# A change to a kernel

A Trainium2 kernel in Tile. Each change is traced through the code before it is run; then its result is given, and at the end why.

## The inputs

From the reference program:

~~~python
D_MODEL = 1024
BATCH = 1
SEQ = 2048
DEPTH = 1
DEC_BATCH = 8
DEC_SEQ = 8
PAST_LEN = 16384
PAGE_SIZE = 128
MIX_WIDTH = D_MODEL
RET_HEADS = 4
RET_DK = (MIX_WIDTH // 2) // RET_HEADS
RET_DV = RET_DK
RET_W = RET_HEADS * RET_DK
HG_HEADS = 4
HG_DK = (MIX_WIDTH - RET_W) // HG_HEADS
HG_DV = HG_DK
HG_W = HG_HEADS * HG_DK
IN_COLS = 4 * RET_W + 4 * HG_W
D_FF = 4 * D_MODEL
CHUNK = 64
ROPE_BASE = 10000.0
NORM_EPS = 1e-6
kernel_name = "retnet_hgrn2_parallel_heads_step"
_drawn_inputs = setup_inputs
def setup_inputs(seed: int = 0) -> dict:
    key = jax.random.key(seed)
    ks = jax.random.split(key, 16)
    f32 = jnp.float32
    nrm = lambda k, shape, s: jax.random.normal(k, shape, f32) * s
    return {
        "x_prompt": nrm(ks[0], (BATCH, SEQ, D_MODEL), 1.0),
        "x_sample": nrm(ks[1], (DEC_BATCH, DEC_SEQ, D_MODEL), 1.0),
        "state_ret": nrm(ks[2], (DEPTH, DEC_BATCH, RET_HEADS, RET_DK, RET_DV), 0.3),
        "state_hgrn": nrm(ks[3], (DEPTH, DEC_BATCH, HG_HEADS, HG_DK, HG_DV), 0.3),
        "norm_mix_w": 1.0 + nrm(ks[4], (DEPTH, D_MODEL), 0.02),
        "w_in": nrm(ks[5], (DEPTH, D_MODEL, IN_COLS), D_MODEL ** -0.5),
        "ret_norm_w": 1.0 + nrm(ks[6], (DEPTH, RET_DV), 0.02),
        "hgrn_norm_w": 1.0 + nrm(ks[7], (DEPTH, HG_DV), 0.02),
        "lb_logits": nrm(ks[8], (DEPTH + 1, HG_W), 0.5),
        "w_out": nrm(ks[9], (DEPTH, MIX_WIDTH, D_MODEL), MIX_WIDTH ** -0.5),
        "norm_ffn_w": 1.0 + nrm(ks[10], (DEPTH, D_MODEL), 0.02),
        "w_up": nrm(ks[11], (DEPTH, D_MODEL, D_FF), D_MODEL ** -0.5),
        "w_down": nrm(ks[12], (DEPTH, D_FF, D_MODEL), D_FF ** -0.5),
        "final_norm_w": 1.0 + nrm(ks[13], (D_MODEL,), 0.02),
    }
def setup_inputs(seed=0):
    import zlib
    import numpy as np
    out = dict(_drawn_inputs(seed))
    spreads = {}
    factors = {'ret_norm_w': 6.779, 'hgrn_norm_w': 6.822, 'norm_ffn_w': 3.486, 'final_norm_w': 2.737}
    for name, (base, spread) in spreads.items():
        noise = np.random.default_rng([zlib.crc32(name.encode()), seed]).standard_normal(out[name].shape)
        drawn = base * np.exp(spread * noise) if base else spread * noise
        out[name] = __import__('jax').numpy.asarray(drawn.astype(out[name].dtype))
    for name, factor in factors.items():
        out[name] = (out[name] * factor).astype(out[name].dtype)
    return out
~~~

## The kernel

This version passes the check below. Parts that the changes do not touch are left out, as marked.

~~~python
import heapq
from collections import deque
from contextlib import ExitStack
import numpy as np
import concourse.bass as bass
from concourse import mybir
F32 = mybir.dt.float32
F32R = mybir.dt.float32r
U8 = mybir.dt.uint8
AF = mybir.ActivationFunctionType
ALU = mybir.AluOpType
P = 128
D = 1024
KB = D // P
SEQ = 2048
NSEQ = 8
SLEN = 8
NS = NSEQ * SLEN
PAST = 16384
H = 4
DK = 128
FF = 4096
# ... lines 23 to 40 stand in the diff
HALF = WT // 2
NQ = FF // (4 * P)
NO = NQ // 2
PAIRS = ((5, 4), (0, 1), (7, 3))
NBP = len(PAIRS) * H
W_BP = 0
W_V = W_BP + 2 * NBP
W_O = W_V + 2 * H
W_UQ0 = W_O + 8
W_DQ0 = W_UQ0 + 4 * NQ
NW = W_DQ0 + 4 * NQ
SETS = [W_UQ0 + 4 * t for t in range(1, NQ)] + [W_DQ0 + 4 * t for t in range(NQ)]
SUMS = {1: (SETS[:3], 30, 180), 2: (SETS[3:7], 30, 130), 3: (SETS[7:], 30, 75)}
T_SUMS = {"T1": ("B12", ALU.subtract, "B11"), "T3": ("B22", ALU.subtract, "B12"), "T2": ("T3", ALU.add, "B11"),
          "T4": ("B21", ALU.subtract, "T2")}
QUARTER = {(0, 0): "B11", (0, 1): "B12", (1, 0): "B21", (1, 1): "B22"}
PLACE = PLACE_OF = {name: q for q, name in QUARTER.items()}
A_PLACE = {"A11": 0, "A12": 1, "A21": 2, "A22": 3}
PRODUCTS = (("A11", "B11"), ("S2", "T2"), ("A12", "B21"), ("S3", "T3"), ("S1", "T1"), ("A22", "T4"), ("S4", "B22"))
OCTET = (("A11", "B11", True, ("U",)), ("A12", "B21", False, ((0, 0),)), ("S1", "T1", True, ((1, 1),)),
         ("S4", "B22", False, ((0, 1),)), ("S3", "T3", True, ((1, 1),)), ("A22", "T4", False, ((1, 0),)),
         ("S2", "T2", True, ("U",)))
LAST_OCTET = (("A11", "B11", True, ("U", (0, 0))), ("S2", "T2", True, ("U",)), ("S1", "T1", True, ((1, 1),)),
              ("S4", "B22", False, ((0, 1),)), ("S3", "T3", True, ((1, 1),)), ("A22", "T4", False, ((1, 0),)),
              ("A12", "B21", True, ((0, 0),)))
STEPS = ((("B11",), ("B11",)), (("B21",), ("B21",)), (("B12",), ("+T1", "T1")), (("B22",), ("B22", "+T3")),
         ((), ("T3", "+T2")), ((), ("+T4", "T4")), ((), ("T2",)))
LAST_STEPS = ((("B11", "B12"), ("B11", "+T1")), (("B22",), ("+T3", "+T2", "T2")), ((), ("T1",)), ((), ("B22",)),
              (("B21",), ("T3",)), ((), ("+T4", "T4")), ((), ("B21",)))
N_ORDER = (0, 1, 4, 5, 2, 3, 6, 7)
C_ID = 0
C_RM = C_ID + P
C_RS = C_RM + H * P
C_GQ = C_RS + H * P
C_GS = C_GQ + H * P
C_KS = C_GS + H * NS
C_KSS = C_KS + H
C_SM = C_KSS + H
NCONST = C_SM + 4
V_MIX, V_FFN, V_FIN, V_RN, V_HN, V_LB = 0, 8, 16, 24, 25, 26
NVEC = V_LB + 2 * H
def in_groups(sample, prompt):
    out = []
    for ns, p0, n in GROUPS:
        out += [sample[:ns], prompt[p0:p0 + n]]
    return np.concatenate(out, 0)
def constants():
# ... lines 88 to 92 left out
    same = (s // SLEN == t // SLEN) & (s < NS) & (t < NS)
    for h, g in enumerate(GAM):
# ... lines 95 to 98 left out
        c[:, C_GS + h * NS:C_GS + (h + 1) * NS] = g ** (np.arange(NS) % SLEN + 1.0)
# ... lines 100 to 103 left out
    for i, w in enumerate(LEVELS + (1,)):
        lv = (s // (2 * w) == t // (2 * w)) & (s % (2 * w) < w) & (t % (2 * w) >= w)
        m[:, i] = lv
        m[:, NLV + i] = lv & (s < NS) & (t < NS) & (w < SLEN)
# ... lines 108 to 110 left out
    m[:, 2 * NLV - 1] = (s == t) & (s < NS)
# ... lines 112 to 120 left out
def lay_out_weights(w_in, w_out, w_up, w_down):
# ... lines 122 to 135 left out
    for ps in ((0, 1), (2, 3)):
        bl = [wo[kind, p, :, n] for n in N_ORDER for p in ps for kind in (1, 0)]
# ... lines 138 to 159 left out
class Kernel:
    def __init__(self, tc, I, O):
        self.tc, self.nc, self.I, self.O = tc, tc.nc, I, O
        self.agenda, self.n_at, self.now = [], 0, 0
    def at(self, when, fn, *a):
        heapq.heappush(self.agenda, (when, self.n_at, fn, a))
        self.n_at += 1
    def later(self, ticks, fn, *a):
        self.at(self.now + ticks, fn, *a)
    def tick(self):
        self.now += 1
        while self.agenda and self.agenda[0][0] <= self.now:
            _, _, fn, a = heapq.heappop(self.agenda)
            fn(*a)
    def flush(self):
        while self.agenda:
            when, _, fn, a = heapq.heappop(self.agenda)
            self.now = max(self.now, when)
            fn(*a)
    def get(self, dt=F32):
        return self.sl.tile([P, self.slab], dt, tag=self.tags[0], name="slab")
    def fetch(self, dst, src):
        i = self.nc.sync.dma_start(dst, src)
        if self.ordered:
            self.tc.keep_in_program_order(i)
    def load(self):
        return self.ld.tile([P, self.slab], F32, tag=self.tags[1], name="ld")
    def getr(self):
        return self.get(F32R)
# ... lines 189 to 196 stand in the diff
                self.plan_pair(kind, 3 * p + 1)
                if p in (0, H - 1):
                    self.plan_pair(kind, 3 * p + 2)
                self.units += [(kind, W_V + 2 * p + j) for j in range(2)]
            self.units += [(kind, W_O + j) for j in range(4 if i else 8)]
        self.n_first = len(self.units)
        self.sums = {}
        for g in range(NFG):
            self.units += [("kept", W_O + 4 + j) for j in range(4)]
            self.units += [("w", W_UQ0 + i) for i in range(4)]
            for t in range(1, NQ):
                self.units += [("x", W_UQ0 + 4 * t, name) for name, _ in PRODUCTS]
            for o in range(NO):
                for name, *_ in LAST_OCTET if o == NO - 1 else OCTET:
                    self.units += [("x", W_DQ0 + 4 * (2 * o + v), name) for v in range(2)]
    def plan_pair(self, kind, bp):
        self.units += [(kind, W_BP + 2 * bp + m) for m in range(2)]
    def raw_tile(self):
# ... lines 215 to 221 stand in the diff
        elif e[0] == "w":
            self.raws[j] = self.feed_raw()
            self.nc.sync.dma_start(self.raws[j], self.I["w"][e[1]])
        elif e[0] == "x":
            self.raws[j] = self.feed_raw()
            src = self.I["w"][e[1] + A_PLACE[e[2]]] if e[2][0] == "A" else self.sums[e[1:]]
            self.nc.sync.dma_start(self.raws[j], src)
    def plan_sums(self, sets, when, pace):
        nc, x = self.nc, {}
        def load(base):
            for name in ("A21", "A22", "A11", "A12"):
                x[name] = self.raw_tile()
                nc.sync.dma_start(x[name], self.I["w"][base + A_PLACE[name]])
        def total(base, name, into, a, op, b):
            nc.vector.tensor_tensor(out=x[into], in0=x[a], in1=x[b], op=op)
            kept = self.sums[base, name] = self.dp.tile([P, WT], F32, name=f"s{base}{name}")
            nc.sync.dma_start(kept, x[into])
        for k, base in enumerate(sets):
            t = when + pace * k
            self.later(t, load, base)
            for j, todo in enumerate((("S1", "A22", "A21", ALU.add, "A22"), ("S3", "A21", "A11", ALU.subtract, "A21"),
                                      ("S2", "A11", "A22", ALU.subtract, "A11"), ("S4", "A12", "A12", ALU.subtract, "A11"))):
                self.later(t + 40 + 6 * j, total, base, *todo)
    def feed_raw(self):
        return self.rp.tile([P, WT], F32, tag="fraw", name="raw", bufs=NFRAW)
    def unit(self, i):
        n, room = len(self.units), 6
        j = i
        while j < n and j <= i + self.ahead:
# ... lines 251 to 253 left out
            if j >= self.w_next:
                lead = 4 if j < self.n_first else 7
                while self.w_load < n and self.w_load <= j + lead and (self.feeding or self.w_load < self.n_first + 4):
# ... lines 257 to 263 left out
    def w_tile(self):
        return self.wp.tile([P, WT], F32R, tag="w", name="w", bufs=6)
    def full_unit(self, j, raw, ticks):
        hi, lo = self.wts[j] = self.w_tile(), self.w_tile()
        if j == 0:
            for cut in (slice(0, HALF), slice(HALF, WT)):
# ... lines 270 to 275 left out
    def issue(self, j):
        nc, e = self.nc, self.units[j]
        if e[0] == "kept":
            self.wts[j] = self.w_tile(), self.w_tile()
            for part, kept in zip(self.wts[j], self.kept[e[1]]):
                nc.sync.dma_start(part.bitcast(F32), kept)
        else:
            self.full_unit(j, self.raws.pop(j), 0 if j < 4 else 4)
    def later_part(self, j, ticks):
        if ticks:
            self.later(ticks, self.second_part, j)
# ... lines 287 to 292 left out
    def next_unit(self):
# ... lines 294 to 297 left out
        if e[0] == "keep":
            self.kept[e[1]] = [self.dp.tile([P, WT], F32, name=f"w{e[1]}{part}") for part in ("hi", "lo")]
            for part, kept in zip(r, self.kept[e[1]]):
                self.nc.sync.dma_start(kept, part.bitcast(F32))
# ... lines 302 to 304 left out
    def take(self, n):
        out = []
        for _ in range(n):
# ... lines 308 to 310 left out
            out.append(self.blocks.popleft())
        return out
    def proj(self, g, blocks, acts):
        if self.singles:
            out = [(self.bank()[:, :c1 - c0], c0, c1) for c0, c1 in g.pieces]
        else:
            pj = self.bank2()
            out = [(pj[:, i, :c1 - c0], c0, c1) for i, (c0, c1) in enumerate(g.pieces)]
        n = len(blocks)
        for j, ((wh, wl), (ah, al)) in enumerate(zip(blocks, acts)):
            for q, (w, a) in enumerate(((wh, ah), (wh, al), (wl, ah))):
                for ps, c0, c1 in out:
                    self.matmul(ps, w, a[:, c0:c1], start=j == 0 and q == 0, stop=j == n - 1 and q == 2)
        return out
    def cut(self, src, hi, lo, T, lag=0):
        self.nc.scalar.copy(hi[:, :T], src[:, :T])
        second = lambda: self.nc.vector.tensor_tensor(out=lo[:, :T], in0=src[:, :T], in1=hi.bitcast(F32)[:, :T], op=ALU.subtract)
        self.later(lag, second) if lag else second()
    def rsqrt(self, out, src, scratch, eps, n=1):
        self.nc.scalar.activation(scratch, src, AF.Ln, bias=eps, scale=1.0 / n)
        self.nc.scalar.activation(out, scratch, AF.Exp, scale=-0.5)
    def sigmoids(self, *todo):
        with self.soon():
            for out, src in todo:
                self.nc.scalar.activation(out, src, AF.Sigmoid)
            self.tc.keep_in_program_order(self.nc.scalar.preload_act_table_set("natural_log_exp_and_others"))
    def mm(self, cols=512):
        return self.pm.tile([P, 512], F32, tag="mm", name="mm")[:, :cols]
    def build(self):
        nc, tc, I = self.nc, self.tc, self.I
# ... lines 341 to 346 stand in the diff
            self.feeding = False
            self.ordered = True
            self.ahead = 2
            self.wts, self.second, self.kept = {}, {}, {}
            self.blocks = deque()
            self.mix_end = [0, 0]
            self.plan_stream()
            self.vec = cp.tile([P, NVEC], F32, name="vec")
            self.ones = cp.tile([P, P], F32, name="ones")
            self.ones_r = cp.tile([P, P], F32R, name="ones_r")
            nc.vector.memset(self.ones, 1.0)
            nc.vector.tensor_copy(self.ones_r, self.ones)
            eps = cp.tile([P, 2], F32, name="eps")
            nc.vector.memset(eps[:, 0:1], EPS)
# ... lines 361 to 378 stand in the diff
            g.pieces = [(0, g.T)] if g.T <= 512 else [(0, g.T // 2), (g.T // 2, g.T)]
            g.segs = [list(range(first)), list(range(first, nch))]
            gs.append(g)
        return gs
    def mixing_pools(self, ctx):
        tc = self.tc
        self.slab, self.tags = SLAB, ("slab", "ld")
        self.mp = ctx.enter_context(tc.tile_pool(name="mp", bufs=1))
        self.sl = ctx.enter_context(tc.tile_pool(name="sl", bufs=NSLAB))
        self.ld = ctx.enter_context(tc.tile_pool(name="ld", bufs=NLD))
        self.singles = True
        self.pj = ctx.enter_context(tc.tile_pool(name="pj", bufs=4, space=bass.MemoryType.PSUM))
        self.pm = ctx.enter_context(tc.tile_pool(name="pm", bufs=4, space=bass.MemoryType.PSUM))
    def feeding_pools(self, ctx):
        tc = self.tc
        self.singles = False
        self.slab, self.tags = FSLAB, ("fslab", "fld")
        self.sl = ctx.enter_context(tc.tile_pool(name="fsl", bufs=NFSLAB, reuse_waits="tile"))
        self.ld = ctx.enter_context(tc.tile_pool(name="fld", bufs=NFLD, reuse_waits="tile"))
        self.rp = ctx.enter_context(tc.tile_pool(name="rp", bufs=NFRAW, reuse_waits="tile"))
        self.feeding = True
        self.pj = ctx.enter_context(tc.tile_pool(name="pf", bufs=4, space=bass.MemoryType.PSUM, reuse_waits="tile"))
    def bank(self):
# ... lines 402 to 408 stand in the diff
        self.ident = con[:, C_ID:C_ID + P]
        nc.scalar.dma_start(self.vec, self.I["vec"])
        nc.scalar.preload_act_table_set("natural_log_exp_and_others")
        self.norm_start(gs[0])
        self.ahead = 5
        self.unit(0)
        self.reset = cp.tile([P, P + NS], F32, name="reset")
        nc.gpsimd.memset(self.reset, 1.0)
        nc.gpsimd.memset(self.reset[:, P:].rearrange("p (c t) -> p c t", t=SLEN)[:, :, 0:1], 0.0)
        self.S = cp.tile([P, 2 * H, P], F32, name="S")
        self.AT = [[cp.tile([P, 3, P], F32, name=f"AT{j}{i}") for i in range(2)] for j in range(2)]
        self.ATs = [cp.tile([P, P], F32, name=f"ATs{j}") for j in range(2)]
        for a in self.AT[0] + self.AT[1] + self.ATs:
            nc.gpsimd.memset(a, 0.0)
# ... lines 423 to 428 stand in the diff
                    self.next_unit()
# ... lines 430 to 447 stand in the diff
            self.out_proj(g)
            self.ffn(g, fs[i + 1] if i + 1 < NFG else None)
    def gather(self, g, dst, tiles):
        for m, to, at in g.sources:
            self.nc.sync.dma_start(dst[:, to], tiles(m)[:, at])
    def masks(self):
        self.fetch(self.msk.rearrange("p m t -> p (m t)"), self.I["msk"])
    def lower_bounds(self, cp):
        nc = self.nc
        l0, l1 = self.vec[:, V_LB:V_LB + H], self.vec[:, V_LB + H:V_LB + 2 * H]
        t = cp.tile([P, 6, H], F32, name="lbt")
        self.lb = cp.tile([P, H], F32, name="lb")
        self.a1 = cp.tile([P, H], F32, name="a1")
        self.na1 = cp.tile([P, H], F32, name="na1")
        mx, e0, e1, sm = t[:, 0], t[:, 1], t[:, 2], t[:, 3]
        nc.vector.tensor_tensor(out=mx, in0=l0, in1=l1, op=ALU.max)
        nc.vector.tensor_tensor(out=t[:, 4], in0=l0, in1=mx, op=ALU.subtract)
        nc.vector.tensor_tensor(out=t[:, 5], in0=l1, in1=mx, op=ALU.subtract)
        nc.scalar.activation(t[:, 1:3], t[:, 4:6], AF.Exp)
        nc.vector.tensor_tensor(out=sm, in0=e0, in1=e1, op=ALU.add)
        nc.vector.reciprocal(sm, sm)
        nc.vector.tensor_tensor(out=self.lb, in0=e0, in1=sm, op=ALU.mult)
        nc.vector.tensor_scalar(out=self.a1, in0=self.lb, scalar1=-1.0, scalar2=1.0, op0=ALU.mult, op1=ALU.add)
        nc.vector.tensor_scalar(out=self.na1, in0=self.a1, scalar1=-1.0, scalar2=None, op0=ALU.mult)
    def x_block(self, g, kb, start=False):
        s = self.get() if start else self.load()
        o = KB * g.off + kb * g.T
        self.fetch(s[:, :g.T], self.I["x"][:, o:o + g.T])
        return s
    def parts(self, src, n):
        t, half = self.getr(), self.slab // 2
        hi, lo = t[:, :n], t[:, half:half + n] if 2 * n <= self.slab else self.getr()[:, :n]
# ... lines 480 to 487 left out
    def both_sums(self, g, parts):
        out = []
        for (c0, c1), (hi, lo) in zip(g.pieces, parts):
            ps = self.mm(c1 - c0)
            self.column_sums(ps, hi, lo)
            out.append(ps)
        return out
    def add_square(self, g, acc, src, eng=None):
        nc, T = self.nc, g.T
# ... lines 497 to 502 left out
    def starts(self, g):
        g.h = []
        g.starts = ([0] if g.ns else []) + [g.ns + C * c for c in range(g.n // C)]
        g.part, g.od = {}, {}
    def tables(self, g):
        cs = self.I["cs"].rearrange("p (a t) -> p a t", a=2)
        g.cos, g.sin = self.get(), self.get()
        self.fetch(g.cos[:, :g.T], cs[:, 0, g.off:g.off + g.T])
        self.fetch(g.sin[:, :g.T], cs[:, 1, g.off:g.off + g.T])
    def norm_start(self, g):
        nc, T = self.nc, g.T
        self.starts(g)
        g.post, g.x = True, []
        for kb in range(KB):
            x, hi, lo = self.x_block(g, kb, True), self.getr(), self.getr()
# ... lines 518 to 524 left out
            g.h.append((hi, lo))
            g.x.append(x)
        part = [None, None]
        def square(kb):
            part[kb % 2] = self.add_square(g, part[kb % 2], g.x[kb], nc.vector)
        def both():
            g.sq = part[0]
            nc.vector.tensor_tensor(out=g.sq[:, :T], in0=g.sq[:, :T], in1=part[1][:, :T], op=ALU.add)
        def factor():
            g.rs, ln = self.get(), self.get()
            for c0, c1 in g.pieces:
                sl = slice(c0, c1)
# ... lines 537 to 539 left out
        for kb in range(KB):
            self.at(24 + 2 * kb, square, kb)
        self.at(24 + 2 * KB, both)
        self.later(0, self.tables, g)
        self.later(60, factor)
# ... lines 545 to 548 left out
    def norm_squares(self, g):
# ... lines 550 to 552 left out
            x["sum"] = self.add_square(g, x["sum"], self.x_block(g, kb), self.nc.vector)
        def split():
            x["parts"] = self.halves(g, x["sum"])
        def factor():
            g.rs, ln = self.get(), self.get()
            for (c0, c1), parts in zip(g.pieces, x["parts"]):
                ps = self.mm(c1 - c0)
                self.column_sums(ps, *parts)
                self.rsqrt(g.rs[:, c0:c1], ps, ln[:, c0:c1], self.eps, D)
        for kb in range(KB):
            self.later(4 + 4 * kb, square, kb)
        self.later(4 * KB + 12, split)
        self.later(4 * KB + 22, factor)
    def norm_apply(self, g):
        t = {}
        def load(kb):
            t[kb] = self.x_block(g, kb, True)
        self.plan_apply(g, t, load, 1, 9)
        self.later(2, self.tables, g)
    def plan_apply(self, g, t, load, start, pace):
        nc, T = self.nc, g.T
        h = g.h_next = {}
        def scale(kb):
            s = t[kb][:, :T]
            nc.vector.scalar_tensor_tensor(out=s, in0=s, scalar=self.vec[:, V_MIX + kb:V_MIX + kb + 1], in1=g.rs[:, :T],
                                           op0=ALU.mult, op1=ALU.mult)
            hi, lo = h[kb] = self.getr(), self.getr()
            nc.scalar.copy(hi[:, :T], s)
        def rest(kb):
            hi, lo = h[kb]
# ... lines 583 to 589 stand in the diff
        nc = self.nc
        if g.ns:
            g.qm = [self.get(), self.get()]
            for q in g.qm:
                nc.gpsimd.memset(q, 0.0)
        g.o, g.oc = {}, {}
        prev = None
        for p in range(H):
            b = {}
            gates = self.gates(g, p - 1, prev) if p > 1 else ()
            if p == H - 1 and nxt is not None:
                self.norm_squares(nxt)
            if p == 0 and not g.post:
                g.h = [g.h_next[kb] for kb in range(KB)]
                self.plan_sums(*SUMS[g.i])
            self.project(g, p, b, gates)
            self.mixer(g, p, b)
            if p == H - 1:
                self.load_heads(g, (0, 1))
            if p in (0, H - 1):
                self.open_gates(g, self.gates(g, p, b))
            if p == 0 and g.post:
                g.post, g.h = False, [g.h_next[kb] for kb in range(KB)]
            if p == H - 1:
                if nxt is not None:
                    self.norm_apply(nxt)
            self.values(g, p, b)
            prev = b
    def block(self, g):
        return self.proj(g, self.take(KB), g.h)
    def normed(self, g, pj):
        z = self.get()
        for ps, c0, c1 in pj:
            with self.soon():
# ... lines 624 to 628 left out
    def soon(self):
        return self.tc.high_priority(SOON)
# ... lines 631 to 648 left out
    def gated(self, g, todo):
        for b, key, col, z, sg in todo:
            q = b[key] = self.get()
            self.later(3, lambda q=q, z=z, sg=sg, col=col: self.nc.vector.scalar_tensor_tensor(
# ... lines 653 to 656 left out
    def project(self, g, p, b, gates=()):
        nc, T = self.nc, g.T
        start = p == 0 and g.post
        if start:
# ... lines 661 to 664 left out
            self.flush()
# ... lines 666 to 685 left out
        self.later(3, forget)
        self.later(3, lambda: nc.vector.tensor_tensor(out=hq[:, :T], in0=z[:, :T], in1=sgq[:, :T], op=ALU.mult))
        for i, key in enumerate(("rq", "rk")):
# ... lines 689 to 695 left out
            self.later(5, lambda q=q, xs=xs: nc.vector.tensor_tensor(out=q[:, :T], in0=q[:, :T], in1=xs[:, :T], op=ALU.add))
            b[key] = q
    def values(self, g, p, b):
# ... lines 699 to 701 left out
        for i0 in range(0, len(g.starts), 4):
            part = g.starts[i0:i0 + 4]
            pj = [self.bank() for _ in range(0, len(part), 2)]
            vs = [self.get() for _ in range(0, len(part), 2)]
            for i, s in enumerate(part):
                cut = slice(i % 2 * 256, i % 2 * 256 + 256)
                for kb in range(KB):
                    hh, hl = g.h[kb]
                    cols = slice((kb % 4) * 256, (kb % 4 + 1) * 256)
# ... lines 711 to 716 left out
                if g.ns and s == 0:
                    b["vs"], b["vrows"] = pair, v[:NS, :2 * P]
                else:
                    b["vc"].append(pair)
                if i % 2 or i == len(part) - 1:
                    with self.soon():
                        nc.scalar.copy(v[:, :cut.stop], pj[i // 2][:, :cut.stop])
    def sample_states(self, which, h):
        out = []
        src = self.I["ret_s"] if which == 0 else self.I["hg_s"]
        for i in range(2):
            s = self.load()
            self.nc.sync.dma_start(s[:, :512].rearrange("p (s v) -> p s v", v=P),
                                   src[4 * i:4 * i + 4, h].rearrange("s d v -> d s v"))
            out.append(s)
# ... lines 732 to 743 left out
    def sample_values(self, g, v):
        nc, out = self.nc, []
        for i in range(2):
            r, w = self.load(), self.getr()
# ... lines 748 to 751 left out
            out.append(w)
        return out
    def sample_keys(self, src, scale):
# ... lines 755 to 757 left out
        nc.scalar.copy(r[:, :192].rearrange("p (i n t) -> p i n t", i=2, n=3),
                       src[:, :NS].rearrange("p (i t) -> p i t", i=2).unsqueeze(2).to_broadcast([P, 2, 3, 32]))
        for i in range(2):
            nc.tensor.transpose(ps[:96, i * P:(i + 1) * P], r[:, 96 * i:96 * i + 96], self.ident)
        k, b = self.getr()[:96, :2 * P], slice(32, 64)
# ... lines 763 to 769 left out
    def sample_update(self, w, kt, s0, which, h, decay):
        nc = self.nc
        dst = self.O["ret_s"] if which == 0 else self.O["hg_s"]
        for i in range(2):
            vm = self.getr()
# ... lines 775 to 800 left out
    def mixer(self, g, p, b):
        nc, T, n0 = self.nc, g.T, g.ns
# ... lines 803 to 808 left out
        cols = [slice(n0 + C * c, n0 + C * (c + 1)) for c in range(n)]
        x = {}
        at = lambda t, fn, *a: self.at(t0 + t, fn, *a)
# ... lines 812 to 814 left out
        def scans():
# ... lines 816 to 819 left out
            if n0:
                nc.vector.tensor_tensor_scan(out=bb[:, :NS], data0=self.reset[:, P:], data1=lf[:, :NS], initial=0.0,
# ... lines 822 to 840 left out
        def kept(i, qk, sg):
# ... lines 842 to 855 left out
        def own_parts():
            x["own_hi"], x["own_lo"] = self.getr(), self.getr()
            self.cut(x["own"], x["own_hi"], x["own_lo"], T, 4)
        def own(sg):
# ... lines 860 to 864 left out
            if a < s0:
                nc.vector.copy_predicated(ATs[:, :NS], msk[:, 2 * NLV - 1, :NS], ps[:, :NS])
# ... lines 867 to 877 left out
        def next_to():
            ps = self.mm(T // 2)
            self.column_sums(ps, *x["next_parts"])
            if n0:
                nc.vector.copy_predicated(odd(ATs[:, :NS]), odd(msk[:, 2 * NLV - 2, :NS]), ps[:, :NS // 2])
# ... lines 883 to 907 left out
        def quad_parts():
            x["quad_hi"], x["quad_lo"] = self.getr(), self.getr()
            self.cut(x["quad"], x["quad_hi"], x["quad_lo"], T, 3)
        def quad(sg):
# ... lines 912 to 919 left out
            for j, i in ((0, LEVELS.index(2)), (1, 0)):
                if nb:
                    nc.vector.copy_predicated(second(ATs[:, :NS]), second(msk[:, NLV + i, :NS]), p4[:, :nb, :, j])
# ... lines 923 to 925 left out
        def level(i, sg):
# ... lines 927 to 931 left out
            else:
                kept(i, x["qk", w], sg)
# ... lines 934 to 948 left out
        def ret_queries():
            nc.vector.tensor_tensor(out=rq[:, n0:T].rearrange("p (c t) -> p c t", t=C), in0=rq[:, n0:T].rearrange("p (c t) -> p c t", t=C),
                                    in1=con[:, C_GQ + p * P:C_GQ + (p + 1) * P].unsqueeze(1).to_broadcast([P, n, C]), op=ALU.mult)
            if n0:
                nc.vector.tensor_tensor(out=rq[:, :NS], in0=rq[:, :NS], in1=con[:, C_GS + p * NS:C_GS + (p + 1) * NS], op=ALU.mult)
# ... lines 954 to 990 left out
        def sample_state(hd):
            last = x["eb"][:, :NS].rearrange("p (s j) -> p s j", j=SLEN)[:, :, SLEN - 1]
            self.sample_update(x["vw"], x["kth" if hd else "ktr", 2], x["s0", hd], hd, p, last if hd else GAM[p] ** SLEN)
        def outputs(i, c):
            first = g.p0 == 0 and c == 0
            a = self.seg_cols(g, g.segs[i])[0]
            for hd, S, qd, kt, am in heads():
                dst = x["po", i][hd][:, cols[c].start - a:cols[c].stop - a]
                nc.tensor.matmul(dst, b["vc"][c][hd], am(i, c), start=True, stop=first)
                if not first:
                    nc.tensor.matmul(dst, S, qd[:, cols[c]], start=False, stop=True)
        def states(c):
            first = g.p0 == 0 and c == 0
# ... lines 1004 to 1006 left out
            for hd, S, qd, kt, am in heads():
                psS = ps[:, hd * P:(hd + 1) * P]
                if first:
# ... lines 1010 to 1063 left out
            for c in seg:
                at(t + 6, outputs, i, c)
                at(t + chunk, states, c)
                t += chunk
            at(t + 1, gate, i, 0)
            at(t + 1, gate, i, 1)
            at(t + 15, lambda i=i: x["gate", i, 0]())
            at(t + 20, lambda i=i: x["gate", i, 1]())
            t += 4
        at(t + 21, self.spill, g, p)
        self.mix_end[p % 2] = t0 + t
    def gate_norm(self, g, po, a, e, gate, eps, o):
        nc = self.nc
        n = e - a
        sq, og = self.get(), self.get()
        nc.scalar.activation(sq[:, :n], po[:, :n], AF.Square)
        hi, lo = self.parts(sq[:, :n], n)
        nc.vector.tensor_tensor(out=og[:, :n], in0=po[:, :n], in1=gate[:, a:e], op=ALU.mult)
        def rest():
            ps = self.mm(n)
            self.column_sums(ps, hi, lo)
            self.rsqrt(sq[:, :n], ps, sq[:, :n], eps, DK)
            nc.vector.tensor_tensor(out=o[:, a:e], in0=og[:, :n], in1=sq[:, :n], op=ALU.mult)
        return rest
    def spill(self, g, p):
        for hd in range(2):
            g.od[p, hd] = self.dp.tile([P, g.T], F32, name=f"o{g.i}{p}{hd}")
            self.nc.sync.dma_start(g.od[p, hd], g.o[p][hd][:, :g.T])
    def load_heads(self, g, ps):
        for p in ps:
# ... lines 1094 to 1102 stand in the diff
    def pair(self, g, slab):
        return slab[:, :g.T].rearrange("p (i t) -> p i t", i=2)
    def matmul(self, out, w, a, **k):
        self.nc.tensor.matmul(out, w, a, **k)
        self.columns += a.shape[-1]
        while self.columns >= TICK:
            self.columns -= TICK
            self.tick()
    def out_part(self, g):
        acts = [a for p in (0, 1) for a in g.oc[p]]
        for n in N_ORDER:
            x = self.x_block(g, n)
            pj = self.proj(g, self.take(4), acts)
            for ps, c0, c1 in pj:
# ... lines 1117 to 1123 stand in the diff
        g.R, g.B, g.ops = [{}, {}], [{}, {}], [{}, {}]
        for n in N_ORDER:
            m, v, i = n // 4, n // 2 % 2, n % 2
            wf = self.vec[:, V_FFN + n:V_FFN + n + 1]
            part = self.load()
            self.gather(g, part, lambda m: m.part[n])
            pj = self.proj(g, self.take(4), acts)
            for h in range(2):
                name = QUARTER[m, h]
                if i == 0:
                    g.R[v][m, h], g.B[v][name] = self.get(), self.get()
                r = self.pair(g, g.R[v][m, h])[:, i]
                nc.vector.tensor_tensor(out=r, in0=pj[h][0], in1=part[:, h * T2:(h + 1) * T2], op=ALU.add)
                nc.scalar.activation(self.pair(g, g.B[v][name])[:, i], r, AF.Copy, scale=wf)
                if i:
                    hi, lo = self.halve(g, g.B[v], name, g.ops[v])
                    self.later(1 + 6 * v + 6 * h, hi)
                    self.later(8 + 6 * v + 6 * h, lo)
    def halve(self, g, B, name, out):
        def first():
            hi, lo = out[name] = self.getr(), self.getr()
            self.nc.scalar.copy(hi[:, :g.T], B[name][:, :g.T])
        def second():
            hi, lo = out[name]
            self.nc.vector.tensor_tensor(out=lo[:, :g.T], in0=B[name][:, :g.T], in1=hi.bitcast(F32)[:, :g.T],
                                         op=ALU.subtract)
        return first, second
    def block_sum(self, g, B, name):
        a, op, b = T_SUMS[name]
# ... lines 1153 to 1155 left out
    def plan_operands(self, g):
        t = 18
        for v in range(2):
            for name in ("T1", "T3", "T2", "T4"):
                self.later(t, self.block_sum, g, g.B[v], name)
                for d, fn in zip((4, 8), self.halve(g, g.B[v], name, g.ops[v])):
                    self.later(t + d, fn)
                t += 9
    def scale_residual(self, g):
        nc, T, T2 = self.nc, g.T, g.T // 2
# ... lines 1166 to 1184 left out
        for k, (h, v, m) in enumerate((h, v, m) for h in range(2) for v in range(2) for m in range(2)):
            self.later(110 + 20 * k, square, v, m, h)
            self.later(350 + 20 * k, scale, v, m, h)
        for h in range(2):
            self.later(280 + 10 * h, split, h)
            self.later(310 + 10 * h, mean, h)
    def pair_parts(self, g, s, more=None):
# ... lines 1192 to 1196 left out
        both = self.getr()
# ... lines 1198 to 1225 left out
    def up_quad(self, g):
# ... lines 1227 to 1229 left out
        for m in range(2):
# ... lines 1231 to 1235 left out
                        for j in range(2):
                            c = i * 512 + (2 * v + j) * P
                            for q, (a, b) in enumerate(((0, 0), (0, 1), (1, 0))):
                                for h in range(2):
                                    self.matmul(pjs[i][:, h], w[k][a][:, c:c + P],
                                                self.pair(g, g.ops[v][QUARTER[k, h]][b])[:, j],
                                                start=v == k == j == q == 0, stop=v == k == j == 1 and q == 2)
            for h in range(2):
                z[m, h] = self.load()
                for i in range(2):
                    nc.scalar.activation(self.pair(g, z[m, h])[:, i], pjs[i][:, h], AF.Relu)
                self.later(3 + 6 * h, square, (m, h), True)
    def up(self, g, t):
        nc, T, T2 = self.nc, g.T, g.T // 2
        b2 = lambda s: self.pair(g, s)
        todo = iter(PRODUCTS)
        def product(ps, first=True):
            _, op = next(todo)
            hi, lo = self.next_weight()
            for i in range(2):
                for kb in range(KB // 2):
                    ah, al = (b2(s)[:, kb % 2] for s in g.ops[kb // 2][op])
                    cols = slice(i * 512 + kb * P, i * 512 + (kb + 1) * P)
                    for j, (w, a) in enumerate(((hi, ah), (hi, al), (lo, ah))):
                        self.matmul(ps[i], w[:, cols], a, start=first and kb == 0 and j == 0,
                                    stop=kb == KB // 2 - 1 and j == 2, skip_group_check=not first)
        def bank2():
            return self.bank2()[:, :, :T2]
        def parts(ps):
            return [ps[:, i] for i in range(2)]
        def add(out, ps, s):
            nc.vector.tensor_tensor(out=b2(out), in0=ps, in1=b2(s), op=ALU.add)
        p1, u2, u3 = self.get(), self.get(), self.get()
        z = {}
        a = bank2()
        product(parts(a))
        nc.scalar.copy(b2(p1), a)
        b = bank2()
        product(parts(b))
        add(u2, b, p1)
        product(parts(a), first=False)
        z[0, 0] = self.load()
        nc.scalar.activation(b2(z[0, 0]), a, AF.Relu)
        d = bank2()
        product(parts(d))
        add(u3, d, u2)
        c = bank2()
        product(parts(c))
        z[1, 1] = self.load()
        add(z[1, 1], c, u3)
        product(parts(d), first=False)
        z[1, 0] = self.load()
        add(z[1, 0], d, u2)
        product(parts(c), first=False)
        z[0, 1] = self.load()
        add(z[0, 1], c, u2)
        square = self.squares(g, t, z)
        for k, q in enumerate(((0, 0), (1, 1), (1, 0), (0, 1))):
            self.later(2 + 6 * k, square, q, q == (0, 0))
    def plan_octets(self, g):
        plan, g.d = [], []
        for o in range(NO):
            B, d = [{}, {}], [{}, {}]
            g.d.append(d)
            def load(e, name, o=o, B=B):
                s = B[e][name] = self.get()
                self.nc.sync.dma_start(s[:, :g.T], g.u[2 * o + e][PLACE[name]])
            for loads, work in LAST_STEPS if o == NO - 1 else STEPS:
# ... lines 1304 to 1309 left out
                plan.append(([lambda e=e, n=n, load=load: load(e, n) for n in loads for e in range(2)], fns))
        return plan
    def plan_steps(self, plan, k, t, ticks):
        if k + 3 < len(plan):
            for j, fn in enumerate(plan[k + 3][0]):
                self.later(t + 1 + j, fn)
        if 0 <= k + 2 < len(plan):
            fns = plan[k + 2][1]
            for j, fn in enumerate(fns):
                self.later(t + 2 + (ticks - 2) * j // len(fns), fn)
    def down(self, g, plan, nxt):
        nc, T, T2 = self.nc, g.T, g.T // 2
# ... lines 1322 to 1331 left out
        for o in range(NO):
            last = o == NO - 1
            for A, B, first, into in LAST_OCTET if last else OCTET:
                self.plan_steps(plan, k, 0, 24)
                end = nxt is None and k == 7 * NO - 1
                if last and k % 7 == 3 and nxt is not None:
                    self.load_heads(nxt, (2, 3))
# ... lines 1339 to 1342 left out
                if first:
                    banks = [self.bank2()[:, :, :T2] for _ in range(2)]
                for v in range(2):
                    w = self.next_weight()
                    for i in range(2):
                        for e in range(2):
                            for f in range(2):
                                c = (2 * e + f) * 256 + i * P
                                for q, (a, b) in enumerate(((0, 0), (0, 1), (1, 0))):
                                    self.matmul(banks[v][:, i], w[a][:, c:c + P], self.pair(g, g.d[o][e][B][b])[:, f],
                                                start=first and e == f == q == 0, stop=e == f == 1 and q == 2,
                                                skip_group_check=not first)
# ... lines 1355 to 1360 left out
                if last and A == "S2":
                    for j, (q, v) in enumerate((q, v) for q in ((1, 1), (0, 1), (1, 0)) for v in range(2)):
                        self.later(3 + 6 * j, add_common, v, q)
                k += 1
    def ffn(self, g, nxt):
# ... lines 1366 to 1380 left out
        self.flush()
    def finish(self, g, hs=(0, 1), per=None):
        nc, T, T2 = self.nc, g.T, g.T // 2
# ... lines 1384 to 1405 left out
        pace, wait, gap, each = (3, 8, 6, 3) if per else (4, 8, 10, 5)
        t1 = 1 + pace * len(todo)
        for k, (np_, h) in enumerate(todo):
            self.later(1 + pace * k, square, np_, h)
            self.later(t1 + wait + gap + each * k, out, np_, h)
        for h in hs:
            self.later(t1 + 2 * h, split, h)
            self.later(t1 + wait + 2 * h, factor, h)
    def outputs(self, g, h):
        o = KB * g.off
# ... lines 1416 to 1422 left out
    def finish_last(self, g, h):
# ... lines 1424 to 1441 left out
        def sums(k):
            if k == n_sum:
                x["ps"] = self.bank2()[:, 0, :w]
                for j, part in enumerate(x["parts"]):
                    nc.tensor.matmul(x["ps"], self.ones_r, part, start=j == 0, stop=False)
# ... lines 1447 to 1455 left out
        for k in range(KB):
            self.later(when[k], square, k)
            if k >= n_sum:
                self.later(when[k] + (11 if k < KB - 1 else 5), sums, k)
        self.later(when[-1] + 10, outs)
def kernel(**inputs):
# ... lines 1462 to 1465 left out
    x = in_groups(a["x_sample"].reshape(NS, D), a["x_prompt"].reshape(SEQ, D))
    parts, off = [], 0
    for ns, p0, n in GROUPS:
        T = ns + n
        parts.append(x[off:off + T].T.reshape(KB, P, T).transpose(1, 0, 2).reshape(P, KB * T))
        off += T
# ... lines 1472 to 1495 left out
    I = {k: nc.dram_tensor(k, v.shape, mybir.dt.from_np(v.dtype), kind="ExternalInput").ap() for k, v in arrays.items()}
    O = {k: nc.dram_tensor(k, s, F32, kind="ExternalOutput").ap() for k, s in outs.items()}
# ... lines 1498 to 1502 left out
    T = NT // NFG
    y = y.reshape(P, NFG, KB, T).transpose(1, 3, 2, 0).reshape(NT, D)
    samples, prompts, off = [], [], 0
    for ns, p0, n in GROUPS:
        samples.append(y[off:off + ns])
        prompts.append(y[off + ns:off + ns + n])
        off += ns + n
# ... lines 1510 to 1517 left out
~~~

## The check

Each version is built for the chip and then run in the instruction-level simulator with its race detector on. The run must end, and the outputs must be finite and agree with the reference within bounds. A version can fail by a data race, a semaphore race, a deadlock, NaN or inf, wrong values, a read of memory that it has not written, or a refusal by the build. The simulator fills memory that was never written with NaN and refuses most reads of bytes that still belong to an earlier tile. Tile gives a tile its slot at its first write; tiles of one tag take their slots in the order in which the code first writes them, while other ready work may be reordered; a deadlock over slots is found when the kernel is built.

## Change 1, to the kernel above

~~~diff
--- before.py
+++ after.py
@@ -23,18 +23,19 @@
 EPS = 1e-6
 C = 128
 TICK = 704
+LEAD = 18
 SOON = None
 SLAB = 576
-NSLAB = 62
+NSLAB = 52
 NLD = 4
 FSLAB = 704
-NFSLAB = 44
+NFSLAB = 36
 NFLD = 4
 NRAW, NFRAW = 6, 16
 LEVELS = (64, 32, 16, 8, 4, 2)
 NLV = len(LEVELS) + 2
 GAM = [1.0 - 2.0 ** (-5.0 - h) for h in range(H)]
-GROUPS = ((0, 0, 512), (0, 512, 512), (0, 1024, 512), (NS, 1536, 512))
+GROUPS = ((0, 0, 512), (0, 512, 512), (NS, 1024, 512), (0, 1536, 512))
 NT = NS + SEQ
 NFG = 3
 WT = 1024
@@ -189,8 +190,10 @@
     def plan_stream(self):
         self.units = []
         for i in range(len(GROUPS)):
-            kind = "kept" if i else "keep"
             for p in range(H):
+                kind = ("keep" if i == 1 else "kept") if i else "w"
+                if p or i > 1:
+                    kind = "kept" if i else "keep"
                 if p > 1:
                     self.plan_pair(kind, 3 * p - 1)
                 self.plan_pair(kind, 3 * p)
@@ -215,7 +218,7 @@
         return self.mp.tile([P, WT], F32, tag="raw", name="raw", bufs=NRAW)
     def load_raw(self, j):
         e = self.units[j]
-        if e[0] == "keep":
+        if e[0] == "keep" or e[0] == "w" and not self.feeding:
             self.raws[j] = self.raw_tile()
             for cut in (slice(0, HALF), slice(HALF, WT)) if j == 0 else (slice(0, WT),):
                 self.fetch(self.raws[j][:, cut], self.I["w"][e[1]][:, cut])
@@ -341,6 +344,7 @@
         with ExitStack() as ctx:
             cp = ctx.enter_context(tc.tile_pool(name="cp", bufs=1))
             self.wp = ctx.enter_context(tc.tile_pool(name="wp", bufs=3))
+            self.oc = ctx.enter_context(tc.tile_pool(name="oc", bufs=8))
             self.dp = ctx.enter_context(tc.tile_pool(name="dp", bufs=1, space=bass.MemoryType.DRAM))
             self.w_next = self.w_load = self.w_use = 0
             self.columns, self.raws = 0, {}
@@ -361,18 +365,19 @@
             nc.vector.memset(eps[:, 1:2], EPS * DK)
             self.eps, self.eps_h = eps[:, 0:1], eps[:, 1:2]
             gs = self.groups(GROUPS)
+            fs = self.feed_groups(gs)
             with ExitStack() as mixing:
                 self.mixing_pools(mixing)
-                self.mix_all(gs)
+                self.mix_all(gs, fs[0])
             with ExitStack() as feeding:
                 self.feeding_pools(feeding)
-                self.feed_all(gs)
+                self.feed_all(fs)
     def groups(self, sizes):
         gs, off = [], 0
         for ns, p0, n in sizes:
             g = type("G", (), {})()
             g.i, g.ns, g.p0, g.n, g.T, g.off = len(gs), ns, p0, n, ns + n, off
-            g.sources = [(g, slice(0, g.T), slice(0, g.T))]
+            g.sources, g.feed = [(g, slice(0, g.T), slice(0, g.T))], False
             off += g.T
             nch = n // C
             first = nch // 2
@@ -402,7 +407,7 @@
         return self.pj.tile([P, 512], F32, tag="pj", name="pj")
     def bank2(self):
         return self.pj.tile([P, 2, 512], F32, tag="pj", name="pj")
-    def mix_all(self, gs):
+    def mix_all(self, gs, first):
         nc, cp = self.nc, self.mp
         con = self.con = cp.tile([P, NCONST], F32, name="con")
         self.msk = cp.tile([P, 2 * NLV, P], U8, name="msk")
@@ -423,6 +428,8 @@
         self.lower_bounds(cp)
         for i, g in enumerate(gs):
             self.mix(g, gs[i + 1] if i + 1 < len(gs) else None)
+            if i == len(gs) - 1:
+                self.load_heads(first, (2, 3))
             self.out_part(g)
             if i == 0:
                 for _ in range(4):
@@ -430,18 +437,17 @@
         self.flush()
         nc.sync.dma_start(self.O["ret_p"].rearrange("h d v -> d h v"), self.S[:, :H])
         nc.sync.dma_start(self.O["hg_p"].rearrange("h d v -> d h v"), self.S[:, H:])
-    def feed_all(self, gs):
+    def feed_groups(self, gs):
         fs, T = [], NT // NFG
         for i in range(NFG):
             g = type("G", (), {})()
-            g.i, g.T, g.off, g.oc = i, T, T * i, {}
+            g.i, g.T, g.off, g.oc, g.feed = i, T, T * i, {}, True
             g.pieces = [(0, T // 2), (T // 2, T)]
             g.sources = [(m, max(m.off, g.off), min(m.off + m.T, g.off + T)) for m in gs]
             g.sources = [(m, slice(a - g.off, b - g.off), slice(a - m.off, b - m.off)) for m, a, b in g.sources if a < b]
             fs.append(g)
-        with self.soon():
-            self.load_heads(fs[0], (2, 3))
-            self.flush()
+        return fs
+    def feed_all(self, fs):
         for i, g in enumerate(fs):
             if i:
                 self.finish(fs[i - 1])
@@ -583,7 +589,7 @@
             nc.vector.tensor_tensor(out=lo[:, :T], in0=t.pop(kb)[:, :T], in1=hi.bitcast(F32)[:, :T], op=ALU.subtract)
         order = (0, 4, 1, 5, 2, 6, 3, 7)
         for i, kb in enumerate(order):
-            self.later(start + pace * i, load, kb)
+            self.later(max(0, start + pace * i - LEAD), load, kb)
             self.later(start + 4 + pace * i, scale, kb)
             self.later(start + 7 + pace * i, rest, kb)
     def mix(self, g, nxt):
@@ -1094,9 +1100,11 @@
             g.oc[p] = []
             for hd in (1, 0):
                 self.later(1 + 3 * len(g.oc[p]) + 6 * (p % 2), self.load_head, g, p, hd)
-                g.oc[p].append((self.getr(), self.getr()))
+                g.oc[p].append((self.oc_tile(g), self.oc_tile(g)))
+    def oc_tile(self, g):
+        return self.oc.tile([P, FSLAB], F32R, tag="oc", name="oc") if g.feed else self.getr()
     def load_head(self, g, p, hd):
-        s = self.get()
+        s = self.raw_tile() if g.feed and not self.feeding else self.get()
         self.gather(g, s, lambda m: m.od[p, hd])
         hi, lo = g.oc[p][1 - hd]
         self.cut(s, hi, lo, g.T, 2)
@@ -1117,7 +1125,7 @@
                 with self.soon():
                     self.nc.vector.tensor_tensor(out=x[:, c0:c1], in0=ps, in1=x[:, c0:c1], op=ALU.add)
             g.part[n] = self.dp.tile([P, g.T], F32, name=f"r{g.i}{n}")
-            self.nc.sync.dma_start(g.part[n], x[:, :g.T])
+            self.later(5, self.nc.sync.dma_start, g.part[n], x[:, :g.T])
     def out_proj(self, g):
         nc, T2 = self.nc, g.T // 2
         acts = [a for p in (2, 3) for a in g.oc[p]]
~~~

### Trace

1. The hunks in order.
- Constants: `LEAD = 18`; `NSLAB` 62 to 52 (tag `slab`); `NFSLAB` 44 to 36 (tag `fslab`); the sample tokens move from group 3 to group 2.
- `plan_stream`: kinds per group and pair. `load_raw`: "w" outside feeding goes through `raw_tile`.
- New pool `oc`, 8 tiles of [P, 704] F32R.
- `fs` is built before mixing; `mix_all(gs, fs[0])`; `g.feed` is added.
- `load_heads(first, (2, 3))` moves into the last mixing group; `feed_all` loses its load and flush.
- `plan_apply` loads run up to 18 ticks earlier.
- `load_heads`/`load_head`: feed groups use `oc` tiles, and `raw` tiles while mixing.
- `out_part`: the DMA to `g.part[n]` is delayed by 5 ticks.

2. Group order. Offsets become 0, 512, 1024, 1600, with widths 512, 512, 576, 512, summing to 2112. `in_groups`, the x layout and the output split all walk `GROUPS`, so they follow. Prompt order is still 0, 512, 1024, 1536, so the recurrent state is carried in order and `first = g.p0 == 0 and c == 0` is still met only in group 0. The widest group is 576, which equals `SLAB`. Closed on the printed lines.

3. Kinds. For i=0: p=0 gives "w", p=1..3 give "keep". For i=1: p=0 gives "keep" (`"keep" if i == 1`), p>0 gives "kept". For i>1 all are "kept". Is any "kept" read before its `self.kept` entry exists? The p=0 units (pairs 0, 1, 2 and W_V+0, +1) are kept during group 1 and first fetched in group 2. The p>0 and W_O units are kept in group 0, since after the loop `kind` is that of p=3. Names are therefore always set first. Closed.

4. "w" in group 0. `load_raw` takes the first branch because `self.feeding` is False, and `issue` sends it to `full_unit`. During mixing the lookahead stops at `self.n_first + 4`, and those four units are "kept" W_O+4..7, so no feeding "w" is loaded as a mixing raw. Closed.

5. `raw` slots. There are six. In group 1 the eight "keep" units of p=0 now share them with `plan_sums`, whose `load` takes four at a time. Can they block one another? The four x tiles need only each other, vector work and their DMAs to be released; a unit's raw tile needs only earlier weight tiles. Four fit in six and neither release waits for a later raw tile. In group 3 the head loads take one raw each, released by `cut`. No cycle is seen.

6. Heads of feed group 0. It covers tokens 0 to 703, from groups 0 and 1. Their `od[p, hd]` for p=2, 3 were spilled before group 3. `gather` writes [:, 0:512] and [:, 512:704] of a 1024-wide raw tile, and `cut` reads 704. The eight `oc` tiles are exactly 2 p x 2 heads x (hi, lo). The next `load_heads(nxt, (2, 3))` is inside `down`, after `out_proj` has read the old eight. The trailing `self.flush()` of `mix_all` empties the agenda before the pools close. Closed.

7. Delayed part store. The arguments of `later` hold `g.part[n]` and `x` by value. The readers are in `out_proj`, after the flush. Tile sees the write before the read. Closed.

8. Space. `oc` takes 8 x 704 x 4 = 22528 bytes per partition. Mixing gives back 10 x 576 x 4 = 23040, feeding gives back 8 x 704 x 4 = 22528. Neither phase grows. Closed.

9. Slots of `slab`. `g.h` holds 16, `h_next` up to 16, tables 2 to 4, heads of p=0, 1 eight, plus the mixer's. The demand rises: the group with `g.qm` and the sample tiles now also has a successor, and an 18-tick lead at pace 9 adds about two x slabs. The supply falls by 10. Most mixer lines are left out, so the peak cannot be formed. Open.

10. Slots of `fslab`. The eight head tiles left this tag; they lived until `out_proj` ended. Is the peak elsewhere? Count at the first `up`.
- `g.R[v][m, h]`: 2 x 4 = 8, from `self.get()` in `out_proj`.
- Operands: `halve` does `hi, lo = out[name] = self.getr(), self.getr()`. `up` reads `g.ops[kb // 2][op]` for the seven names B11, T2, B21, T3, T1, T4, B22, v = 0 and 1. That is 7 x 2 x 2 = 28, all read again by every `up` through the seventh.
- `p1, u2, u3 = self.get(), self.get(), self.get()`: 3 more.
The total is 39, at most 38 of them live at once since `u3` is first written after the last read of `p1`, against 36 slots; 44 held it with room over.

11. Are the 28 really complete before `p1`? `plan_operands` starts at 18 and steps by 9 for eight sums, ending near 90. `up_quad` is 192 matmuls of 352 columns, 67584 / 704 = 96 ticks. So they are planned to be written ahead of or about the first `up`, and in any case its seven products need all 28.

12. Could R be free by then? `scale_residual` plans `square` over (v, m, h) from 110 + 20k, `split` at 280, `mean` at 310 and `scale` at 350 + 20k. One `up` is 7 x 24 x 352 / 704 = 84 ticks, so these fall inside the ups. The bodies are left out, but v, m, h are R's indices and `pair_parts` takes `both = self.getr()`, a slab first written after `p1`. With slots given in code order, the scaling cannot run ahead of `p1` to release R. `down` also produces the quarters (m, h) per v, the shape of R, so R appears to live on to `finish`.

13. What follows. R plus operands fill 36 of 36. `nc.scalar.copy(b2(p1), a)` needs a slot. `product(parts(a), first=False)` writes the bank that this copy must read first, so TensorE stops there. The operands are released only by later products of later ups, and R only after scaling. Even with a slot for `p1`, `u2` would be missing. Reordering of other ready work does not help, since every release lies behind the copy.

14. Does the separate `oc` pool help? Its eight slots are another pool's and idle during `up`; they cannot serve `fslab`. `z` tiles come from `fld`, already excluded from the 39. The count stands.

15. Weighing. Kinds, head loads, part stores and space close on their lines. The slot shortage in `fslab` is independent of schedule, and the shrunken `slab` tag is a second possible place of the same kind, met earlier if it is short. Both are cycles over slots, found when the kernel is built. The remaining doubt is the unseen lifetime of R. The forecast is a deadlock.

Verdict before the run: it deadlocks (chance of passing: 12 in 100).

### Result

The version deadlocked.

~~~text
DeadlockException: Deadlock detected!
Tile slab_13362 (needed by I-13363, InstTensorTensor from kernel.py::1162) is waiting for a slot of tag 'fslab' of pool 'fsl' (bufs=36); all of that tag's slots are held by slab_12824, slab_12828, slab_12876, slab_12877, slab_12905, slab_12909, slab_12957, slab_12958, slab_12973, slab_12974, slab_12987, slab_12991, slab_13052, slab_13053, slab_13065, slab_13066, slab_13069, slab_13138, slab_13139, slab_13153, slab_13154, slab_13178, slab_13179, slab_13202, slab_13203, slab_13226, slab_13227, slab_13268, slab_13269, slab_13300, slab_13301, slab_13324, slab_13325, slab_13338, slab_13348, slab_13 [cut]
Tile w_13584 (needed by I-13586, InstTensorCopy from kernel.py::276) is waiting for a slot of tag 'w' (without tag= or offset=, a tile's tag is its name) of pool 'wp' (bufs=6); all of that tag's slots are held by w_13410, w_13411, w_13517, w_13518, w_13549, w_13550.
Tile raw_13905 (needed by I-13906, InstDMACopy from kernel.py::231) is waiting for a slot of tag 'fraw' of pool 'rp' (bufs=16); all of that tag's slots are held by raw_13254, raw_13259, raw_13408, raw_13446, raw_13479, raw_13515, raw_13547, raw_13582, raw_13614, raw_13653, raw_13694, raw_13731, raw_13767, raw_13799, raw_13834, raw_13869.
If the tiles on a line above must be live at the same time, raise bufs= for their tag or give some of them another tag.
  line 1507, in kernel: with _tile.TileContext(nc) as tc:
~~~

## Trying a fix

Steps 10 to 13 found the shortage: `NFSLAB` at 36. The message stops earlier than `p1`, at slab_13362 in `plan_operands`, with bufs=36 full; its slab list is cut. The stalled `w` and `fraw` lines follow. Restoring 44 slots needs 22528 bytes, taken from `NFRAW`'s read-ahead.

~~~diff
--- before.py
+++ after.py
@@ -30,7 +30,7 @@
 NLD = 4
 FSLAB = 704
-NFSLAB = 36
+NFSLAB = 44
 NFLD = 4
-NRAW, NFRAW = 6, 16
+NRAW, NFRAW = 6, 10
 LEVELS = (64, 32, 16, 8, 4, 2)
 NLV = len(LEVELS) + 2
~~~

With 44 slots the feed phase has the count that held it before, and its head tiles now sit in `oc`. Six raw tiles return 24576 bytes for the 22528 taken, so space fits. The risk is `fraw`: a lead of 7 keeps eight raws, plus one or two whose second part is pending, likely within ten. Left-out users of that tag, or a second fault further on, remain possible. A pass is more likely than not. Chance of passing: 77 in 100.

The patched version passed the check.

The build now orders all instructions and the check passes, though the patched version was not run on a chip. This cures the fault with real slots and keeps `oc`, the new `GROUPS` and `NSLAB = 52`. It gives up the `NFSLAB` cut and six tiles of weight read-ahead. That 40 to 43 slots fall short is not shown. The stopped line itself is left out, and the forecast's raw count leans on left-out lines.

## Why change 1 failed

Slabs that must be live together have to fit their tag's `bufs`; the message states this rule. The stopped instruction is a TensorTensor at line 1162. Change 1 shifts this part by 8 lines, so it is line 1154 of the first listing, among the left-out lines of `block_sum`. It is a T sum, whose output needs a slab while its two source slabs are still held. Before the change, the eight slots that the finished heads had left served these sums as well.

On a chip. The build stops while the instructions are being ordered, so no program exists and nothing reaches a chip.

The trace in hindsight. Step 10 decided it: `R` plus 28 operand slabs leave no room in 36, and its 39 recounts.

Step 11's plan is true, as it ends at 81 + 8 = 89 ticks; the build stopped inside that plan, at a T sum.

Step 13 is false in naming `p1` as the waiter: the message names a TensorTensor, and `p1` is written by `nc.scalar.copy`. The count there omits the source slabs of the sums.

Step 12 rested on left-out bodies. Step 9's doubt about `slab` is settled for the patched version, which keeps `NSLAB = 52` and passes.

To carry over. When tiles move out of a shared tag and `bufs` is cut by their number, recount the tag at its own peak, including the source slabs that sums still hold while their output is allocated. Tiles already released before that peak save nothing there.
